# A change to a kernel

A Trainium2 kernel in Tile for eight cores. Each change is traced through the code before it is run; then its result is given, and at the end why.

## The inputs

From the reference program:

~~~python
D_MODEL = 1024
BATCH = 1
SEQ = 1024
DEPTH = 1
GRID_W = 64
CTX_LEN = 256
D_FOURIER = 256
FOURIER_GROUPS = 4
D_CONV = 256
CONV_WIDTH = 31
N_NA_HEADS = 8
NA_HEAD_DIM = 64
D_NA = N_NA_HEADS * NA_HEAD_DIM
WIN_ROWS = 8
WIN_COLS = 16
QKV_START = D_FOURIER + 2 * D_CONV
KV_START = QKV_START + D_NA
D_IN = QKV_START + 3 * D_NA
D_MIX = D_FOURIER + D_CONV + D_NA
D_FF = 4 * D_MODEL
N_MOD = 6
RMS_EPS = 1e-6
LN_EPS = 1e-5
kernel_name = "hymba_style_fourier_conformer_natten_dit"
_drawn_inputs = setup_float32
def setup_float32(seed: int = 0) -> dict:
    key = jax.random.key(0)
    ks = jax.random.split(key, 24)
    def nrm(k, shape, scale):
        return jax.random.normal(k, shape, jnp.float32) * scale
    return {
        "x": nrm(ks[0], (BATCH, SEQ, D_MODEL), 1.0),
        "c": nrm(ks[1], (BATCH, D_MODEL), 1.0),
        "ctx": nrm(ks[2], (BATCH, CTX_LEN, D_MODEL), 1.0),
        "c_ctx": nrm(ks[3], (D_MODEL,), 1.0),
        "ada_w": nrm(ks[4], (DEPTH, D_MODEL, N_MOD * D_MODEL), D_MODEL ** -0.5),
        "ada_b": nrm(ks[5], (DEPTH, N_MOD * D_MODEL), 0.02),
        "norm1_g": 1.0 + nrm(ks[6], (DEPTH, D_MODEL), 0.05),
        "norm2_g": 1.0 + nrm(ks[7], (DEPTH, D_MODEL), 0.05),
        "w_in": nrm(ks[8], (DEPTH, D_MODEL, D_IN), D_MODEL ** -0.5),
        "w_fourier": nrm(ks[9], (DEPTH, D_FOURIER, D_FOURIER), D_FOURIER ** -0.5),
        "conv_dw_w": nrm(ks[10], (DEPTH, CONV_WIDTH, D_CONV), CONV_WIDTH ** -0.5),
        "conv_dw_b": nrm(ks[11], (DEPTH, D_CONV), 0.02),
        "conv_norm_g": 1.0 + nrm(ks[12], (DEPTH, D_CONV), 0.05),
        "conv_norm_b": nrm(ks[13], (DEPTH, D_CONV), 0.02),
        "conv_pw_w": nrm(ks[14], (DEPTH, D_CONV, D_CONV), D_CONV ** -0.5),
        "conv_pw_b": nrm(ks[15], (DEPTH, D_CONV), 0.02),
        "na_rpb": nrm(ks[16], (DEPTH, N_NA_HEADS, 2 * WIN_ROWS - 1, 2 * WIN_COLS - 1), 0.1),
        "w_out": nrm(ks[17], (DEPTH, D_MIX, D_MODEL), D_MIX ** -0.5),
        "mlp_w1": nrm(ks[18], (DEPTH, D_MODEL, D_FF), D_MODEL ** -0.5),
        "mlp_w2": nrm(ks[19], (DEPTH, D_FF, D_MODEL), D_FF ** -0.5),
        "final_norm_g": 1.0 + nrm(ks[20], (D_MODEL,), 0.05),
    }
def setup_float32(seed=0):
    import zlib
    import numpy as np
    out = dict(_drawn_inputs(seed))
    spreads = {}
    factors = {'norm1_g': 3.158,
     'conv_dw_b': 8.0,
     'conv_norm_g': 5.448,
     'conv_norm_b': 27.729,
     'conv_pw_b': 21.424,
     'na_rpb': 8.0}
    for name, (base, spread) in spreads.items():
        noise = np.random.default_rng([zlib.crc32(name.encode()), seed]).standard_normal(out[name].shape)
        drawn = base * np.exp(spread * noise) if base else spread * noise
        out[name] = __import__('jax').numpy.asarray(drawn.astype(out[name].dtype))
    for name, factor in factors.items():
        out[name] = (out[name] * factor).astype(out[name].dtype)
    return out
def setup_inputs():
    return {k: jnp.asarray(v).astype(jnp.bfloat16) for k, v in setup_float32(0).items()}
~~~

## The kernel

This version passes the check below.

~~~python
import numpy as np
import concourse.bass as bass
from concourse import mybir
from concourse.replica_groups import get_cc_xor_peer_info
BF = mybir.dt.bfloat16
F32 = mybir.dt.float32
ALU = mybir.AluOpType
ACTF = mybir.ActivationFunctionType
AX = mybir.AxisListType
POOL = mybir.EngineType.Pool
GROUPS = [list(range(8))]
NEG = -1e30
I32 = mybir.dt.int32
MAGIC = 1597463007
def input_shard_spec():
    return {"ctx": (None, ("core_a", "core_b", "hbm"), None), "mlp_w1": (None, None, "hbm"), "mlp_w2": (None, "hbm", None)}
def _bf16(a):
    import ml_dtypes
    return np.ascontiguousarray(a.astype(ml_dtypes.bfloat16))
def _token_of(core):
    p = np.arange(128)
    return 64 * (p % 16) + 8 * core + p // 16
def _const_a():
    c = np.zeros((128, 384), np.float64)
    c[:, 0:128] = np.eye(128)
    c[:, 128:256] = 1.0 / 1024
    c[:, 256:384] = 1.0 / 256
    return _bf16(c)
def _const_b():
    c = np.zeros((128, 504), np.float64)
    a = np.arange(64)
    ang = 2 * np.pi * np.outer(a, a) / 64
    for g in range(2):
        s = slice(64 * g, 64 * g + 64)
        c[s, 64 * g : 64 * g + 64] = np.cos(ang) / 8
        c[s, 128 + 64 * g : 128 + 64 * g + 64] = -np.sin(ang) / 8
    w = np.zeros((120, 8, 31))
    for cc in range(8):
        for dr in range(15):
            w[cc * 15 + dr, 7 - cc, 22 - dr] = 1
    c[:120, 256:504] = w.reshape(120, 248)
    return _bf16(c)
def _dft_tables():
    t = np.zeros((8, 128, 8, 256), np.float64)
    for core in range(8):
        to = _token_of(core)
        for r in range(8):
            ang = 2 * np.pi * (np.outer(_token_of(r), to) % 1024) / 1024
            t[core, :, r, :128] = np.cos(ang) / 32
            t[core, :, r, 128:] = np.sin(ang) / 32
    return _bf16(t.reshape(8 * 128, 2048))
def _masks():
    m = np.full((8, 128, 3, 8, 16), NEG)
    for core in range(8):
        for p in range(128):
            r, c = p % 16, 8 * core + p // 16
            rs = min(max(r - 4, 0), 8)
            cs = min(max(c - 8, 0), 48)
            for j in range(3):
                for k in range(8):
                    kc = 8 * (core - 1 + j) + k
                    if cs <= kc < cs + 16:
                        m[core, p, j, k, rs : rs + 8] = 0
    return _bf16(m.reshape(8 * 128, 384))
def _peer(arm, rank_from, rank_to):
    base = int(arm.logical) - int(arm.logical) % 8
    return get_cc_xor_peer_info(base + rank_from, rank_from ^ rank_to)
def _engines(info):
    return bin(info.peer_dma_mask).count("1")
def kernel(tc, ins, outs):
    nc = tc.nc
    te, ve, se, ge = nc.tensor, nc.vector, nc.scalar, nc.gpsimd
    d_ca = nc.inline_tensor(_const_a(), name="const_a")
    d_cb = nc.inline_tensor(_const_b(), name="const_b")
    d_dft = nc.inline_tensor(_dft_tables(), name="dft_tab")
    d_msk = nc.inline_tensor(_masks(), name="mask_tab")
    with (
        tc.sbuf_pool(name="main", bufs=1) as sb,
        tc.sbuf_pool(name="overlaid", bufs=1) as ov,
        tc.sbuf_pool(name="work", bufs=2) as wk,
        tc.psum_pool(name="pg", bufs=3) as pg,
        tc.psum_pool(name="po", bufs=1) as po,
        tc.psum_pool(name="ps", bufs=2) as ps2,
        tc.manual_schedule(),
    ):
        def T(shape, dt, name):
            return sb.tile(shape, dt, name=name)
        def O(shape, dt, name, at):
            return ov.tile(shape, dt, name=name, offset=at)
        def G(shape, dt=F32):
            return pg.tile(shape, dt, name="g", tag="g")
        def S():
            return ps2.tile([128, 2, 512], F32, name="s", tag="s")
        ca = T([128, 384], BF, "ca")
        cb = T([128, 504], BF, "cb")
        ident = ca[:, 0:128]
        ones1k = ca[:, 128:256]
        crow = T([16, 128], BF, "crow")
        vrow_a = T([56, 128], BF, "vrow_a")
        vrow_b = T([22, 128], BF, "vrow_b")
        dwbr = T([1, 256], BF, "dwbr")
        dwrow = T([31, 256], BF, "dwrow")
        x_nat = T([128, 1024], BF, "x_nat")
        c_nat = O([32, 1024], BF, "c_nat", 36864)
        ada1 = O([128, 8, 256], BF, "ada1", 36864 + 4096)
        ada2 = T([128, 8, 512], BF, "ada2")
        win = O([128, 8, 2304], BF, "win", 0)
        wf = T([128, 2, 256], BF, "wf")
        wpw = T([128, 2, 256], BF, "wpw")
        w1 = T([128, 8, 2048], BF, "w1")
        dft = T([128, 8, 256], BF, "dft")
        msk = T([128, 3, 8, 16], BF, "msk")
        tbias = T([120, 8, 24], BF, "tbias")
        m1g = T([128, 8, 4], F32, "m1g")
        m2g = T([128, 8, 4], F32, "m2g")
        ctxg = T([128, 8, 256], BF, "ctxg")
        ufg = T([128, 8, 256], BF, "ufg")
        vx = T([128, 2, 1536], BF, "vx")
        kv = T([128, 1032], BF, "kv")
        kvl = T([128, 1032], BF, "kvl")
        kvr = T([128, 1032], BF, "kvr")
        hnp = T([128, 8, 128], BF, "hnp")
        yr = [T([128, 4, 128], BF, f"yr{i}") for i in range(2)]
        gath = [nc.dram_tensor(f"gath{t}", [16, 8, 2, 1024], BF) for t in range(4)]
        eps6 = T([128, 1], F32, "eps6")
        ve.memset(eps6[:], 1e-6)
        junk = T([128, 512], BF, "junk")
        ve.memset(junk[:], 1.0)
        scr = T([128, 1], F32, "scr")
        se.activation(scr[:], eps6[:], ACTF.Tanh)
        ld = nc.sync.dma_start
        la = nc.scalar.dma_start
        lg = nc.gpsimd.dma_start
        lg(out=ca[:], in_=d_ca[:, :])
        lg(out=crow[0:8, :], in_=ins["c"][0].rearrange("(k p) -> k p", p=128))
        lg(out=crow[8:16, :], in_=ins["c_ctx"].rearrange("(k p) -> k p", p=128))
        pids = nc.sync.partition_id()
        pida = nc.scalar.partition_id()
        pidv = nc.vector.partition_id()
        ada = ins["ada_w"][0].rearrange("(k p) f -> p k f", p=128)
        ld(out=ada1[:], in_=ada[:, :, bass.ds(pids * 256, 256)])
        xv = ins["x"][0].rearrange("(r w) f -> w r f", w=64)
        for c, (eng, pid) in enumerate([(la, pida)] * 4 + [(ld, pids)] * 4):
            eng(out=x_nat[16 * c : 16 * c + 16, :], in_=xv[bass.ds(pid * 8 + c, 1), :, :].squeeze(0))
        lg(out=vrow_a[0:48, :], in_=ins["ada_b"][0].rearrange("(k p) -> k p", p=128))
        lg(out=vrow_a[48:56, :], in_=ins["norm1_g"][0].rearrange("(k p) -> k p", p=128))
        lg(out=dwrow[:], in_=ins["conv_dw_w"][0])
        lg(out=c_nat[:], in_=ins["ctx"][0])
        rpb = ins["na_rpb"][0]
        def load_rpb(lo, hi):
            for c in range(lo, hi):
                lg(out=tbias[15 * c : 15 * c + 15, :, :], in_=rpb[:, :, c : c + 24].rearrange("h d k -> d h k"))
        winv = ins["w_in"][0].rearrange("(k p) f -> p k f", p=128)
        def load_win(a, b, step):
            for k in range(0, 8, step):
                ld(out=win[:, k : k + step, a:b], in_=winv[:, k : k + step, a:b])
        load_win(256, 768, 1)
        ld(out=msk[:].rearrange("p j k r -> p (j k r)"), in_=d_msk[bass.ds(pids * 128, 128), :])
        load_win(1280, 1792, 1)
        load_win(1792, 2304, 1)
        load_win(768, 1280, 1)
        load_win(0, 256, 2)
        at = 0
        for nm, n in [("norm2_g", 8), ("conv_norm_g", 2), ("conv_norm_b", 2), ("conv_pw_b", 2), ("final_norm_g", 8)]:
            src = ins[nm] if nm == "final_norm_g" else ins[nm][0]
            ld(out=vrow_b[at : at + n, :], in_=src.rearrange("(k p) -> k p", p=128))
            at += n
        ld(out=dwbr[:], in_=ins["conv_dw_b"][:, :])
        ld(out=wpw[:], in_=ins["conv_pw_w"][0].rearrange("(k p) f -> p k f", p=128))
        ld(out=wf[:], in_=ins["w_fourier"][0].rearrange("(k p) f -> p k f", p=128))
        dftv = d_dft[bass.ds(pids * 128, 128), :].rearrange("p (r f) -> p r f", f=256)
        for r in range(0, 8, 2):
            ld(out=dft[:, r : r + 2], in_=dftv[:, r : r + 2])
        for k in range(8):
            ld(out=ada2[:, k], in_=ada[:, k, bass.ds(pids * 512 + 2048, 512)])
        with tc.collective(
            replica_groups=GROUPS,
            shared_outs=[m1g[:], m2g[:], ctxg[:], ufg[:], vx[:], kvl[:], kvr[:], hnp[:], yr[0][:], yr[1][:], *(g[:, :, :, :] for g in gath)],
            sems=13,
        ) as cc:
            s_m1, s_m2, s_ctx, s_uf, s_v, s_kv, s_hn, s_y0, s_y1, *s_g = cc.sems
            def bcast(dst, src, sem, pat, buf):
                inc = cc.remote_dma_broadcast_einops(dst, src, remote_sem=sem, repeat=pat)
                return lambda: cc.wait_inc(sem, inc, acquire=[buf])
            def warm(n):
                if n:
                    g = G([128, 512])
                    for _ in range(n):
                        te.matmul(g[:], lhsT=junk[:, 0:128], rhs=junk[:], start=True, stop=True)
            def rsqrt_col(x, scale, eps, name):
                n = x.shape[0]
                xm, xh, y, t = (T([n, 1], F32, f"{name}_{i}") for i in range(4))
                sh = T([n, 1], I32, f"{name}_i")
                ve.tensor_scalar(xm[:], x, scale, eps, ALU.mult, ALU.add)
                ve.tensor_scalar(sh[:], xm[:].bitcast(I32), 1, None, ALU.logical_shift_right)
                ve.tensor_scalar(y[:].bitcast(I32), sh[:], -1, MAGIC, ALU.mult, ALU.add)
                ve.tensor_scalar(xh[:], xm[:], -0.5, None, ALU.mult)
                for _ in range(2):
                    ve.scalar_tensor_tensor(t[:], xh[:], y[:], y[:], ALU.mult, ALU.mult)
                    ve.scalar_tensor_tensor(y[:], t[:], 1.5, y[:], ALU.add, ALU.mult)
                return y
            warm(9)
            cp = G([128, 16], BF)
            te.transpose(cp[:], crow[:], ident[0:16, 0:16])
            cth = T([128, 16], F32, "cth")
            se.activation(cth[:], cp[:], ACTF.Tanh, scale=0.5)
            csil = T([128, 2, 8], BF, "csil")
            ve.scalar_tensor_tensor(csil[:].rearrange("p w k -> p (w k)"), cth[:], 1.0, cp[:], ALU.add, ALU.mult)
            se.activation(scr[:], eps6[:], ACTF.Sqrt)
            warm(3)
            m1p = G([128, 4])
            for b in range(2):
                for k in range(8):
                    te.matmul(m1p[:, 2 * b : 2 * b + 2], lhsT=ada1[:, k, 128 * b : 128 * b + 128], rhs=csil[:, :, k], start=k == 0, stop=k == 7)
            m1 = T([128, 4], F32, "m1")
            ve.tensor_scalar(m1[:], m1p[:], 0.5, None, ALU.mult)
            wait_m1 = bcast(m1g[:], m1[:], s_m1, "R p f -> S p R f", m1g[:])
            dump = O([128, 1024], BF, "dump", 45056)
            ssx = T([128, 2], F32, "ssx")
            ssc = T([32, 1], F32, "ssc")
            se.activation(dump[:, 0:512], x_nat[:, 0:512], ACTF.Square, accum_out=ssx[:, 0:1])
            ve.scalar_tensor_tensor(dump[:, 512:1024], x_nat[:, 512:1024], 1.0, x_nat[:, 512:1024], ALU.mult, ALU.mult, accum_out=ssx[:, 1:2])
            ve.tensor_tensor(ssx[:, 0:1], ssx[:, 0:1], ssx[:, 1:2], ALU.add)
            rx = T([128, 1], F32, "rx")
            rc = T([32, 1], F32, "rc")
            se.activation(rx[:], ssx[:, 0:1], ACTF.Sqrt, bias=eps6[:], scale=1.0 / 1024)
            ve.reciprocal(rx[:], rx[:])
            dumc = O([32, 1024], BF, "dumc", 47104)
            se.activation(dumc[:], c_nat[:], ACTF.Square, accum_out=ssc[:])
            se.activation(rc[:], ssc[:], ACTF.Sqrt, bias=eps6[0:32], scale=1.0 / 1024)
            xs = O([128, 1024], BF, "xs", 53248)
            ve.tensor_scalar(xs[:], x_nat[:], rx[:], None, ALU.mult)
            vap = G([128, 56], BF)
            te.transpose(vap[:], vrow_a[:], ident[0:56, 0:56])
            vec_a = T([128, 56], F32, "vec_a")
            ve.tensor_copy(vec_a[:], vap[:])
            n1g = vec_a[:, 48:56]
            dwp = G([128, 2, 32], BF)
            for b in range(2):
                te.transpose(dwp[:, b, 0:31], dwrow[:, 128 * b : 128 * b + 128], ident[0:31, 0:31])
            dww = T([128, 2, 31], BF, "dww")
            dwf = T([128, 31], F32, "dwf")
            se.activation(dwf[:], dwp[:, 1, 0:31], ACTF.Copy, scale=0.5)
            se.activation(dww[:], dwp[:, :, 0:31], ACTF.Copy, scale=0.5)
            warm(9)
            xp = [G([128, 4, 128], BF) for _ in range(2)]
            for j in range(8):
                te.transpose(xp[j % 2][:, j // 2], xs[:, 128 * j : 128 * j + 128], ident)
            warm(4)
            wait_m1()
            lg(out=cb[:], in_=d_cb[:, :])
            load_rpb(0, 8)
            ms1 = T([128, 16, 2], F32, "ms1")
            ve.tensor_tensor(
                ms1[:], m1g[:].rearrange("p r (b w) -> p (r b) w", w=2), vec_a[:, 0:16].unsqueeze(2).to_broadcast([128, 16, 2]), ALU.add
            )
            a1 = T([128, 8, 2], F32, "a1")
            ve.scalar_tensor_tensor(a1[:], ms1[:, 8:16], 1.0, n1g.unsqueeze(2).to_broadcast([128, 8, 2]), ALU.add, ALU.mult)
            hn_t = T([128, 8, 128], BF, "hn")
            hn = hn_t[:]
            for j in range(8):
                if j % 2:
                    se.activation(hn[:, j], xp[1][:, j // 2], ACTF.Identity, bias=ms1[:, j, 0:1], scale=a1[:, j, 0:1])
                else:
                    ve.tensor_scalar(hn[:, j], xp[0][:, j // 2], a1[:, j, 0:1], ms1[:, j, 0:1], ALU.mult, ALU.add)
            se.activation(scr[:], eps6[:], ACTF.Tanh)
            diag = O([128, 2, 31, 128], BF, "diag", 57344)
            for t0 in range(0, 31, 4):
                n = min(4, 31 - t0)
                ge.tensor_tensor(
                    diag[:, 0, t0 : t0 + n],
                    ident.unsqueeze(1).to_broadcast([128, n, 128]),
                    dww[:, 0, t0 : t0 + n].unsqueeze(2).to_broadcast([128, n, 128]),
                    ALU.mult,
                )
            def diag_act(lo, hi):
                for t in range(lo, hi):
                    se.activation(diag[:, 1, t], ident, ACTF.Copy, scale=dwf[:, t : t + 1])
            wsel = cb[0:120, 256:504].rearrange("p (c d) -> p c d", d=31)
            sel = O([120, 16, 8, 16], BF, "sel", 53248)
            for kr in range(16):
                ve.tensor_copy(sel[:, kr], wsel[:, :, 15 - kr : 31 - kr])
            bias = T([128, 8, 3, 8, 16], BF, "bias")
            def bias_rows(lo, hi):
                for kr in range(lo, hi, 2):
                    bp = G([128, 2, 8, 3, 8])
                    for i in range(2):
                        te.matmul(
                            bp[:, i].rearrange("p h j k -> p (h j k)"),
                            lhsT=sel[:, kr + i].rearrange("p c r -> p (c r)"),
                            rhs=tbias[:].rearrange("p h k -> p (h k)"),
                            start=True,
                            stop=True,
                        )
                    for i in range(2):
                        ve.tensor_tensor(bias[:, :, :, :, kr + i], bp[:, i], msk[:, :, :, kr + i].unsqueeze(1).to_broadcast([128, 8, 3, 8]), ALU.add)
            diag_act(0, 4)
            ap_, gp_ = G([128, 2, 128]), G([128, 2, 128])
            for b in range(2):
                for k in range(8):
                    te.matmul(gp_[:, b], lhsT=win[:, k, 512 + 128 * b : 640 + 128 * b], rhs=hn[:, k], start=k == 0, stop=k == 7)
            for b in range(2):
                for k in range(8):
                    te.matmul(ap_[:, b], lhsT=win[:, k, 256 + 128 * b : 384 + 128 * b], rhs=hn[:, k], start=k == 0, stop=k == 7)
            gth = T([128, 2, 128], F32, "gth")
            se.activation(gth[:], gp_[:], ACTF.Tanh, scale=0.5)
            vsend = T([128, 2, 128], BF, "vsend")
            ve.scalar_tensor_tensor(vsend[:], gth[:], 1.0, ap_[:], ALU.add, ALU.mult)
            wait_v = bcast(vx[:, :, 256:1280], vsend[:], s_v, "R p b e -> S p b (R e)", vx[:])
            diag_act(4, 12)
            kp = G([128, 4, 128])
            for b in range(4):
                for k in range(8):
                    te.matmul(kp[:, b], lhsT=win[:, k, 1280 + 128 * b : 1408 + 128 * b], rhs=hn[:, k], start=k == 0, stop=k == 7)
            se.copy(kv[:, 0:512].rearrange("p (b t) -> p b t", b=4), kp[:])
            cxs = O([32, 1024], BF, "cxs", 49152)
            ve.reciprocal(rc[:], rc[:])
            ve.tensor_scalar(cxs[:], c_nat[:], rc[:], None, ALU.mult)
            xpc = G([128, 8, 32], BF)
            for j in range(8):
                te.transpose(xpc[:, j], cxs[:, 128 * j : 128 * j + 128], ident[0:32, 0:32])
            hct = T([128, 8, 32], F32, "hct")
            hc = T([128, 8, 32], BF, "hc")
            ve.tensor_tensor(hct[:], xpc[:], a1[:, :, 1:2].to_broadcast([128, 8, 32]), ALU.mult)
            ve.tensor_tensor(hc[:], hct[:], ms1[:, 0:8, 1:2].to_broadcast([128, 8, 32]), ALU.add)
            bias_rows(0, 8)
            vpp = G([128, 512])
            for k in range(8):
                te.matmul(vpp[:], lhsT=hn[:, k], rhs=win[:, k, 1792:2304], start=k == 0, stop=k == 7)
            kvv = kv[:, 512:1032].rearrange("p (h e) -> p h e", e=65)
            ve.memset(kvv[:, :, 64:65], 1.0)
            ve.tensor_copy(kvv[:, :, 0:64], vpp[:].rearrange("p (h e) -> p h e", e=64))
            for arm in tc.SwitchCoreId([POOL], n=128):
                r = int(arm.logical) % 8
                left, right = (r - 1) % 8, (r + 1) % 8
                for dst, to in ((kvr, left), (kvl, right)):
                    pi = _peer(arm, r, to)
                    cc.remote_dma(dst[:], kv[:], remote_sem=s_kv, pid=pi.peer_pid, routing_id=pi.peer_routing_id, dma_engine_mask=pi.peer_dma_mask)
            diag_act(12, 22)
            csend = T([128, 8, 32], BF, "csend")
            ccp = G([128, 8, 32])
            for b in range(8):
                for k in range(8):
                    te.matmul(ccp[:, b], lhsT=win[:, k, 1280 + 128 * b : 1408 + 128 * b], rhs=hc[:, k], start=k == 0, stop=k == 7)
            ve.tensor_copy(csend[:], ccp[:])
            wait_c = bcast(ctxg[:], csend[:], s_ctx, "R p b e -> S p b (R e)", ctxg[:])
            wait_v()
            def wait_kv():
                for arm in tc.SwitchCoreId([POOL], n=128):
                    r = int(arm.logical) % 8
                    tot = _engines(_peer(arm, (r - 1) % 8, r)) + _engines(_peer(arm, (r + 1) % 8, r))
                    cc.wait_inc(s_kv, tot, acquire=[kvl[:], kvr[:]])
            vwin = T([128, 2, 608], BF, "vwin")
            def conv_window():
                for b in range(2):
                    vxb = vx[:, b].rearrange("p (w r) -> p w r", r=16)
                    ve.memset(vxb[:, 0:16, 0:1], 0.0)
                    ve.memset(vxb[:, 80:96, 15:16], 0.0)
                    ve.tensor_copy(vxb[:, 0:16, 1:16], vxb[:, 64:80, 0:15])
                    ve.tensor_copy(vxb[:, 80:96, 0:15], vxb[:, 16:32, 1:16])
                for b in range(2):
                    ve.tensor_copy(vwin[:, b], vx[:, b, bass.ds(pidv * 128 + 16, 608)])
            onerow = T([1, 128], BF, "onerow")
            ve.memset(onerow[:], 1.0)
            cst = {}
            cv = T([128, 2, 128], F32, "cv")
            def conv_taps(b):
                cvp = G([128, 128])
                te.matmul(cvp[:], lhsT=onerow[:], rhs=dwbr[:, 128 * b : 128 * b + 128], start=True, stop=False)
                for t in range(31):
                    te.matmul(cvp[:], lhsT=vwin[:, b, 16 * t : 16 * t + 128], rhs=diag[:, b, t], start=False, stop=t == 30)
                ve.tensor_copy(cv[:, b], cvp[:])
            bias_rows(8, 12)
            qp = G([128, 4, 128])
            for b in range(4):
                for k in range(8):
                    te.matmul(qp[:, b], lhsT=win[:, k, 768 + 128 * b : 896 + 128 * b], rhs=hn[:, k], start=k == 0, stop=k == 7)
            qt = T([128, 4, 128], BF, "qt")
            se.activation(qt[:], qp[:], ACTF.Copy, scale=0.125)
            diag_act(22, 31)
            up = G([128, 256])
            for k in range(8):
                te.matmul(up[:], lhsT=hn[:, k], rhs=win[:, k, 0:256], start=k == 0, stop=k == 7)
            uf = T([128, 256], BF, "uf")
            ve.tensor_copy(uf[:], up[:])
            wait_kv()
            wait_u = bcast(ufg[:], uf[:], s_uf, "R p f -> S p R f", ufg[:])
            wait_c()
            wait_u()
            conv_window()
            bias_rows(12, 16)
            conv_taps(0)
            wout = O([128, 8, 1024], BF, "wout", 36864)
            wov = ins["w_out"][0].rearrange("(k p) f -> p k f", p=128)
            for k in (2, 3, 0, 1, 4, 5, 6, 7):
                ld(out=wout[:, k], in_=wov[:, k])
            w1v = ins["mlp_w1"][0].rearrange("(k p) f -> p k f", p=128)
            w2v = ins["mlp_w2"][0].rearrange("(k p) f -> p k f", p=128)
            for q in range(4):
                for k in range(0, 8, 2):
                    ld(out=w1[:, k : k + 2, 512 * q : 512 * q + 512], in_=w1v[:, k : k + 2, 512 * q : 512 * q + 512])
            w2 = O([128, 16, 1024], BF, "w2", 0)
            for k in range(16):
                ld(out=w2[:, k], in_=w2v[:, k])
            fgd = O([128, 8, 128], BF, "fgd", 73728)
            fm = T([128, 2, 2, 256], BF, "fm")
            def fourier_fold():
                for b in range(2):
                    fmp = G([128, 2, 256])
                    for s in range(2):
                        te.matmul(fmp[:, s], lhsT=cb[:, 128 * s : 128 * s + 128], rhs=wf[:, b], start=True, stop=True)
                    ve.tensor_copy(fm[:, b], fmp[:])
            mixt = T([128, 8, 128], BF, "mixt")
            vctx = T([128, 2, 8, 65], BF, "vctx")
            def ctx_values():
                vcg = G([128, 2, 4, 128], BF)
                for t in range(2):
                    for b in range(4):
                        te.transpose(vcg[:, t, b], ctxg[:, 4 + b, 128 * t : 128 * t + 128], ident)
                ve.memset(vctx[:, :, :, 64:65], 1.0)
                ve.tensor_copy(vctx[:, :, :, 0:64], vcg[:].rearrange("p t b (h e) -> p t (b h) e", e=64))
            def conv_norm():
                st = T([128, 6], F32, "bnst")
                mv = T([128, 2], F32, "bnmv")
                ve.bn_stats(st[:], cv[:].rearrange("p b e -> p (b e)"))
                ve.bn_aggr(mv[:], st[:])
                rs = rsqrt_col(mv[:, 1:2], 1.0, 1e-5, "rcv")
                zn = T([128, 2, 128], BF, "zn")
                ve.tensor_scalar(zn[:], cv[:], mv[:, 0:1], rs[:], ALU.subtract, ALU.mult)
                cst["zn"] = zn
            def conv_mid():
                zp = G([128, 2, 128], BF)
                for b in range(2):
                    te.transpose(zp[:, b], cst["zn"][:, b], ident)
                cz = T([128, 2, 128], F32, "cz")
                cth2 = T([128, 2, 128], F32, "cth2")
                cs = T([128, 2, 128], BF, "cs")
                for b in range(2):
                    ve.tensor_scalar(cz[:, b], zp[:, b], cng[:, b : b + 1], cnb[:, b : b + 1], ALU.mult, ALU.add)
                se.activation(cth2[:], cz[:], ACTF.Tanh, scale=0.5)
                ve.scalar_tensor_tensor(cs[:], cth2[:], 1.0, cz[:], ALU.add, ALU.mult)
                cst["cs"] = cs
            def conv_out():
                pwp = G([128, 2, 128])
                for o in range(2):
                    for b in range(2):
                        te.matmul(pwp[:, o], lhsT=wpw[:, b, 128 * o : 128 * o + 128], rhs=cst["cs"][:, b], start=b == 0, stop=b == 1)
                for o in range(2):
                    se.activation(mixt[:, 2 + o], pwp[:, o], ACTF.Identity, bias=pwb[:, o : o + 1], scale=0.5)
            def fourier_seq():
                pc = T([128, 2, 256], BF, "pc")
                fp = G([128, 2, 256])
                for b in range(2):
                    for r in range(8):
                        te.matmul(fp[:, b], lhsT=ufg[:, r, 128 * b : 128 * b + 128], rhs=dft[:, r], start=r == 0, stop=r == 7)
                ve.tensor_copy(pc[:], fp[:])
                cst["pc"] = pc
            def fourier_out():
                fo = G([128, 2, 128])
                for o in range(2):
                    n = 0
                    for b in range(2):
                        for s in range(2):
                            te.matmul(fo[:, o], lhsT=fm[:, b, s, 128 * o : 128 * o + 128], rhs=cst["pc"][:, b, 128 * s : 128 * s + 128], start=n == 0, stop=n == 3)
                            n += 1
                ve.tensor_copy(mixt[:, 0:2], fo[:])
            def modulation2():
                m2p = G([128, 4])
                for b in range(4):
                    for k in range(8):
                        te.matmul(m2p[:, b : b + 1], lhsT=ada2[:, k, 128 * b : 128 * b + 128], rhs=csil[:, 0, k : k + 1], start=k == 0, stop=k == 7)
                m2 = T([128, 4], F32, "m2")
                ve.tensor_scalar(m2[:], m2p[:], 0.5, None, ALU.mult)
                bcast(m2g[:], m2[:], s_m2, "R p f -> S p R f", m2g[:])()
            kvw = [kvl, kv, kvr]
            o_nat = T([128, 8, 64], BF, "o_nat")
            prs, pts, ogs = {}, {}, {}
            def scores(pair):
                sps, work = {}, []
                for h in (2 * pair, 2 * pair + 1):
                    rows_ = slice(64 * (h % 2), 64 * (h % 2) + 64)
                    sp = sps[h] = S()
                    bh = bias[:, h].rearrange("p j k r -> p (j k r)")
                    for bank, width in ((0, 320), (1, 64)):
                        te.matmul(sp[:, bank, 0:width], lhsT=ident, rhs=bh[:, 320 * bank : 320 * bank + width], start=True, stop=False, skip_group_check=True)
                    cols = slice(128 * pair, 128 * pair + 128)
                    kl, ko, kr_ = (t[rows_, cols] for t in kvw)
                    work.append([(0, 0, kl, False), (0, 128, ko, False), (0, 256, kr_[:, 0:64], True), (1, 0, kr_[:, 64:128], False), (1, 64, ctxg[rows_, pair, :], True)])
                for n in range(5):
                    for i, h in enumerate((2 * pair, 2 * pair + 1)):
                        bank, at_, rhs, stop = work[i][n]
                        w = rhs.shape[-1]
                        te.matmul(sps[h][:, bank, at_ : at_ + w], lhsT=qt[64 * i : 64 * i + 64, pair], rhs=rhs, start=False, stop=stop, skip_group_check=True)
                for h in (2 * pair, 2 * pair + 1):
                    nm = wk.tile([128, 1], F32, name="nm", tag="nm")
                    ve.tensor_reduce(nm[:], sps[h][:, :, 0:320], AX.XY, ALU.max, negate=True)
                    prs[h] = wk.tile([128, 640], BF, name="pr", tag="pr")
                    se.activation(prs[h][:].rearrange("p (b e) -> p b e", b=2), sps[h][:, :, 0:320], ACTF.Exp, bias=nm[:])
            def turn(h):
                tp = G([128, 5, 128], BF)
                for b in range(5):
                    te.transpose(tp[:, b], prs[h][:, 128 * b : 128 * b + 128], ident)
                pts[h] = wk.tile([128, 5, 128], BF, name="pt", tag="pt")
                if h % 2:
                    ve.tensor_copy(pts[h][:], tp[:])
                else:
                    se.copy(pts[h][:], tp[:])
            def values(h):
                if h % 2 == 0:
                    ogs[h // 2] = po.tile([128, 2, 65], F32, name="og", tag="og")
                og_ = ogs[h // 2]
                for b in range(5):
                    v = kvw[b][:, 512 + 65 * h : 577 + 65 * h] if b < 3 else vctx[:, b - 3, h]
                    te.matmul(og_[:, h % 2], lhsT=pts[h][:, b], rhs=v, start=b == 0, stop=b == 4)
                if h % 2:
                    rec = wk.tile([128, 2], F32, name="rec", tag="rec")
                    ve.reciprocal(rec[:], og_[:, :, 64])
                    ve.tensor_tensor(o_nat[:, h - 1 : h + 1], og_[:, :, 0:64], rec[:].unsqueeze(2).to_broadcast([128, 2, 64]), ALU.mult)
            def heads_out(b):
                op = G([128, 128], BF)
                te.transpose(op[:], o_nat[:, 2 * b : 2 * b + 2].rearrange("p h e -> p (h e)"), ident)
                ve.tensor_copy(mixt[:, 4 + b], op[:])
            xt = T([128, 8, 128], BF, "xt")
            vec_b = T([128, 22], F32, "vec_b")
            n2g, cng, cnb, pwb, fg = (vec_b[:, a:b] for a, b in ((0, 8), (8, 10), (10, 12), (12, 14), (14, 22)))
            def raw_transposes():
                xtp = G([128, 8, 128], BF)
                for j in range(8):
                    te.transpose(xtp[:, j], x_nat[:, 128 * j : 128 * j + 128], ident)
                ve.tensor_copy(xt[:], xtp[:])
            def vectors():
                vbp = G([128, 22], BF)
                te.transpose(vbp[:], vrow_b[:], ident[0:22, 0:22])
                ve.tensor_copy(vec_b[:], vbp[:])
            pp = {}
            def project(js, ks, first=False, last=False):
                if first:
                    pp[0], pp[1] = S(), S()
                for j in js:
                    for k in ks:
                        te.matmul(
                            pp[j // 4][:, 0, 128 * (j % 4) : 128 * (j % 4) + 128],
                            lhsT=wout[:, k, 128 * j : 128 * j + 128],
                            rhs=mixt[:, k],
                            start=first and k == ks[0] and j % 4 == 0,
                            stop=last and k == ks[-1],
                            skip_group_check=True,
                        )
            scores(0)
            vectors()
            ctx_values()
            raw_transposes()
            fourier_fold()
            gaps = {
                0: [lambda: conv_taps(1), conv_norm],
                1: [fourier_seq, conv_mid],
                2: [lambda: heads_out(0), fourier_out, conv_out, lambda: heads_out(1), modulation2, lambda: warm(1)],
                3: [lambda: project(range(8), (2, 3, 0, 1, 4, 5), first=True)],
            }
            for pair in range(4):
                turn(2 * pair)
                turn(2 * pair + 1)
                if pair < 3:
                    scores(pair + 1)
                    values(2 * pair)
                    values(2 * pair + 1)
                for f in gaps[pair]:
                    f()
            values(6)
            heads_out(2)
            values(7)
            project(range(8), (6,))
            se.activation(scr[:], eps6[:], ACTF.Sqrt)
            ms2 = T([128, 32], F32, "ms2")
            ve.tensor_tensor(ms2[:], m2g[:].rearrange("p r b -> p (r b)"), vec_a[:, 16:48], ALU.add)
            g1, sh2, sc2, g2 = (ms2[:, 8 * i : 8 * i + 8] for i in range(4))
            a2 = T([128, 8], F32, "a2")
            ve.scalar_tensor_tensor(a2[:], sc2, 1.0, n2g, ALU.add, ALU.mult)
            ht = O([128, 8, 128], F32, "ht", 32768)
            warm(2)
            heads_out(3)
            warm(1)
            sqh = T([128, 8, 128], BF, "sqh")
            tg = T([128, 4, 128], F32, "tg")
            project(range(8), (7,), last=True)
            warm(6)
            for j in range(4):
                ve.scalar_tensor_tensor(ht[:, j], pp[0][:, 0, 128 * j : 128 * j + 128], g1[:, j : j + 1], xt[:, j], ALU.mult, ALU.add)
                se.activation(tg[:, j], pp[1][:, 0, 128 * j : 128 * j + 128], ACTF.Copy, scale=g1[:, 4 + j : 5 + j])
            ve.tensor_tensor(ht[:, 4:8], tg[:], xt[:, 4:8], ALU.add)
            se.activation(sqh[:, 0:4], ht[:, 0:4], ACTF.Square)
            ve.tensor_tensor(sqh[:, 4:8], ht[:, 4:8], ht[:, 4:8], ALU.mult)
            sph = G([128, 128])
            for j in range(8):
                te.matmul(sph[:], lhsT=ones1k, rhs=sqh[:, j], start=j == 0, stop=j == 7)
            warm(7)
            rh = T([128, 128], F32, "rh")
            se.activation(rh[:], sph[:], ACTF.Sqrt, bias=eps6[:])
            ve.reciprocal(rh[:], rh[:])
            hr = O([128, 8, 128], F32, "hr", 53248)
            hn2 = T([128, 8, 128], BF, "hn2")
            for j in range(8):
                if j % 2:
                    ge.tensor_tensor(hr[:, j], ht[:, j], rh[:], ALU.mult)
                    ve.tensor_scalar(hn2[:, j], hr[:, j], a2[:, j : j + 1], sh2[:, j : j + 1], ALU.mult, ALU.add)
                else:
                    ve.tensor_tensor(hr[:, j], ht[:, j], rh[:], ALU.mult)
                    se.activation(hn2[:, j], hr[:, j], ACTF.Identity, bias=sh2[:, j : j + 1], scale=a2[:, j : j + 1])
            for arm in tc.SwitchCoreId([POOL], n=128):
                r = int(arm.logical) % 8
                pi = _peer(arm, r, r ^ 1)
                cc.remote_dma(hnp[:], hn2[:], remote_sem=s_hn, pid=pi.peer_pid, routing_id=pi.peer_routing_id, dma_engine_mask=pi.peer_dma_mask)
                cc.wait_inc(s_hn, _engines(_peer(arm, r ^ 1, r)), acquire=[hnp[:]])
            for j in range(8):
                ve.tensor_scalar(fgd[:, j], ident, fg[:, j : j + 1], None, ALU.mult)
            h1 = [O([128, 16, 128], BF, f"h1_{i}", 57344 + 4096 * i) for i in range(2)]
            for i, src in enumerate((hn2, hnp)):
                for q in range(4):
                    fpx = G([128, 4, 128])
                    for f in range(4):
                        for k in range(8):
                            te.matmul(fpx[:, f], lhsT=w1[:, k, 128 * (4 * q + f) : 128 * (4 * q + f) + 128], rhs=src[:, k], start=k == 0, stop=k == 7)
                    rl = wk.tile([128, 4, 128], BF, name="rl", tag="rl")
                    se.activation(rl[:], fpx[:], ACTF.Relu)
                    ve.tensor_tensor(h1[i][:, 4 * q : 4 * q + 4], rl[:], rl[:], ALU.mult)
            ysend = O([128, 8, 128], BF, "ysend", 57344 + 8192)
            for jj in range(2):
                yp = G([128, 4, 128])
                for j4 in range(4):
                    j = 4 * jj + j4
                    for k in range(16):
                        te.matmul(yp[:, j4], lhsT=w2[:, k, 128 * j : 128 * j + 128], rhs=h1[1][:, k], start=k == 0, stop=k == 15)
                se.copy(ysend[:, 4 * jj : 4 * jj + 4], yp[:])
                for arm in tc.SwitchCoreId([POOL], n=128):
                    r = int(arm.logical) % 8
                    pi = _peer(arm, r, r ^ 1)
                    hs = slice(4 * jj, 4 * jj + 4)
                    cc.remote_dma(yr[jj][:], ysend[:, hs], remote_sem=(s_y0, s_y1)[jj], pid=pi.peer_pid, routing_id=pi.peer_routing_id, dma_engine_mask=pi.peer_dma_mask)
            for jj in range(2):
                for arm in tc.SwitchCoreId([POOL], n=128):
                    r = int(arm.logical) % 8
                    cc.wait_inc((s_y0, s_y1)[jj], _engines(_peer(arm, r ^ 1, r)), acquire=[yr[jj][:]])
            outv = outs[0][0].rearrange("(r R c) f -> r R c f", R=8, c=8)
            h2 = O([128, 8, 128], BF, "h2", 57344 + 12288)
            pend = []
            def flush():
                while pend:
                    pend.pop()()
            nat = [S(), S()]
            ssp = po.tile([128, 2, 65], F32, name="og", tag="og")[:, 0, 0:1]
            fin = T([128, 1024], BF, "fin")
            rf = T([128, 1], F32, "rf")
            for j in range(8):
                yp = G([128, 128])
                for k in range(16):
                    te.matmul(yp[:], lhsT=w2[:, k, 128 * j : 128 * j + 128], rhs=h1[0][:, k], start=k == 0, stop=False)
                te.matmul(yp[:], lhsT=ident, rhs=yr[j // 4][:, j % 4], start=False, stop=True)
                ve.scalar_tensor_tensor(h2[:, j], yp[:], g2[:, j : j + 1], ht[:, j], ALU.mult, ALU.add)
                sq2 = wk.tile([128, 128], BF, name="sq2", tag="sq2")
                se.activation(sq2[:], h2[:, j], ACTF.Square)
                flush()
                def post(j=j, sq2=sq2):
                    te.matmul(nat[j // 4][:, 0, 128 * (j % 4) : 128 * (j % 4) + 128], lhsT=h2[:, j], rhs=fgd[:, j], start=True, stop=True)
                    te.matmul(ssp, lhsT=sq2[:], rhs=ones1k[:, 0:1], start=j == 0, stop=j == 7)
                pend.append(post)
            flush()
            se.activation(rf[:], ssp, ACTF.Sqrt, bias=eps6[:])
            ve.reciprocal(rf[:], rf[:])
            se.activation(fin[:, 0:512], nat[0][:, 0], ACTF.Copy, scale=rf[:])
            ve.tensor_scalar(fin[:, 512:1024], nat[1][:, 0], rf[:], None, ALU.mult)
            for q in range(4):
                tk = slice(32 * q, 32 * q + 32)
                for arm in tc.SwitchCoreId([POOL], n=128):
                    r = int(arm.logical) % 8
                    if r == 0:
                        cc.wait_entry_barrier(synchronizes=[m1g[:]])
                        cc.wait_inc(s_g[q], sum(_engines(_peer(arm, k, 0)) for k in range(1, 8)), acquire=[gath[q][:, :, :, :]])
                    else:
                        pi = _peer(arm, r, 0)
                        cc.remote_dma(gath[q][:, r].rearrange("r c f -> c r f"), fin[tk], remote_sem=s_g[q], pid=pi.peer_pid, routing_id=pi.peer_routing_id, dma_engine_mask=pi.peer_dma_mask)
            with tc.If(pids == 0):
                for c in range(8):
                    nc.sync.dma_start(out=outv[:, 0, c], in_=fin[16 * c : 16 * c + 16])
                for q in range(4):
                    nc.sync.dma_start(out=outv[:, 1:8, 2 * q : 2 * q + 2], in_=gath[q][:, 1:8])
~~~

## The check

Each version is built for the chip and then run in the instruction-level simulator with its race detector on. The run must end, and the outputs must be finite and agree with the reference within bounds. A version can fail by a data race, a semaphore race, a deadlock, NaN or inf, wrong values, a read of memory that it has not written, or a refusal by the build. The simulator fills memory that was never written with NaN and refuses most reads of bytes that still belong to an earlier tile. Tile gives a tile its slot at its first write; tiles of one tag take their slots in the order in which the code first writes them, while other ready work may be reordered; a deadlock over slots is found when the kernel is built. The race detector takes semaphore waits and drains, with what follows from them, as order. Queue order serves between TensorE's matmuls and transposes, except in the row-tile case below; on another engine it does not order a compute instruction's write after an earlier compute instruction's read, whatever the distance. It also counts as data races, when nothing orders them, two engines on one PSUM bank and 32-partition quadrant, reads included; two matmuls from different row tiles of one tiling mode into one bank and quadrant; and two Pool instructions in which different Q7 cores both read or both write the same 16 partitions, the cores being counted from each operand's start partition. A wait on an engine's compute instruction covers its earlier compute instructions. Most reads of SBUF or PSUM bytes last written under another tensor's name are refused, padding included.

## Change 1, to the kernel above

~~~diff
--- before.py
+++ after.py
@@ -187,17 +187,17 @@
                     g = G([128, 512])
                     for _ in range(n):
                         te.matmul(g[:], lhsT=junk[:, 0:128], rhs=junk[:], start=True, stop=True)
-            def rsqrt_col(x, scale, eps, name):
+            def rsqrt_col(x, scale, eps, name, en):
                 n = x.shape[0]
                 xm, xh, y, t = (T([n, 1], F32, f"{name}_{i}") for i in range(4))
                 sh = T([n, 1], I32, f"{name}_i")
-                ve.tensor_scalar(xm[:], x, scale, eps, ALU.mult, ALU.add)
-                ve.tensor_scalar(sh[:], xm[:].bitcast(I32), 1, None, ALU.logical_shift_right)
-                ve.tensor_scalar(y[:].bitcast(I32), sh[:], -1, MAGIC, ALU.mult, ALU.add)
-                ve.tensor_scalar(xh[:], xm[:], -0.5, None, ALU.mult)
+                en.tensor_scalar(xm[:], x, scale, eps, ALU.mult, ALU.add)
+                en.tensor_scalar(sh[:], xm[:].bitcast(I32), 1, None, ALU.logical_shift_right)
+                en.tensor_scalar(y[:].bitcast(I32), sh[:], -1, MAGIC, ALU.mult, ALU.add)
+                en.tensor_scalar(xh[:], xm[:], -0.5, None, ALU.mult)
                 for _ in range(2):
-                    ve.scalar_tensor_tensor(t[:], xh[:], y[:], y[:], ALU.mult, ALU.mult)
-                    ve.scalar_tensor_tensor(y[:], t[:], 1.5, y[:], ALU.add, ALU.mult)
+                    en.scalar_tensor_tensor(t[:], xh[:], y[:], y[:], ALU.mult, ALU.mult)
+                    en.scalar_tensor_tensor(y[:], t[:], 1.5, y[:], ALU.add, ALU.mult)
                 return y
             warm(9)
             cp = G([128, 16], BF)
@@ -336,7 +336,7 @@
                 for dst, to in ((kvr, left), (kvl, right)):
                     pi = _peer(arm, r, to)
                     cc.remote_dma(dst[:], kv[:], remote_sem=s_kv, pid=pi.peer_pid, routing_id=pi.peer_routing_id, dma_engine_mask=pi.peer_dma_mask)
-            diag_act(12, 22)
+            diag_act(12, 31)
             csend = T([128, 8, 32], BF, "csend")
             ccp = G([128, 8, 32])
             for b in range(8):
@@ -370,14 +370,13 @@
                 for t in range(31):
                     te.matmul(cvp[:], lhsT=vwin[:, b, 16 * t : 16 * t + 128], rhs=diag[:, b, t], start=False, stop=t == 30)
                 ve.tensor_copy(cv[:, b], cvp[:])
-            bias_rows(8, 12)
+            conv_window()
             qp = G([128, 4, 128])
             for b in range(4):
                 for k in range(8):
                     te.matmul(qp[:, b], lhsT=win[:, k, 768 + 128 * b : 896 + 128 * b], rhs=hn[:, k], start=k == 0, stop=k == 7)
             qt = T([128, 4, 128], BF, "qt")
             se.activation(qt[:], qp[:], ACTF.Copy, scale=0.125)
-            diag_act(22, 31)
             up = G([128, 256])
             for k in range(8):
                 te.matmul(up[:], lhsT=hn[:, k], rhs=win[:, k, 0:256], start=k == 0, stop=k == 7)
@@ -387,8 +386,7 @@
             wait_u = bcast(ufg[:], uf[:], s_uf, "R p f -> S p R f", ufg[:])
             wait_c()
             wait_u()
-            conv_window()
-            bias_rows(12, 16)
+            bias_rows(8, 16)
             conv_taps(0)
             wout = O([128, 8, 1024], BF, "wout", 36864)
             wov = ins["w_out"][0].rearrange("(k p) f -> p k f", p=128)
@@ -409,7 +407,7 @@
                     fmp = G([128, 2, 256])
                     for s in range(2):
                         te.matmul(fmp[:, s], lhsT=cb[:, 128 * s : 128 * s + 128], rhs=wf[:, b], start=True, stop=True)
-                    ve.tensor_copy(fm[:, b], fmp[:])
+                    (se.copy, ve.tensor_copy)[b](fm[:, b], fmp[:])
             mixt = T([128, 8, 128], BF, "mixt")
             vctx = T([128, 2, 8, 65], BF, "vctx")
             def ctx_values():
@@ -418,15 +416,15 @@
                     for b in range(4):
                         te.transpose(vcg[:, t, b], ctxg[:, 4 + b, 128 * t : 128 * t + 128], ident)
                 ve.memset(vctx[:, :, :, 64:65], 1.0)
-                ve.tensor_copy(vctx[:, :, :, 0:64], vcg[:].rearrange("p t b (h e) -> p t (b h) e", e=64))
+                se.copy(vctx[:, :, :, 0:64], vcg[:].rearrange("p t b (h e) -> p t (b h) e", e=64))
             def conv_norm():
                 st = T([128, 6], F32, "bnst")
                 mv = T([128, 2], F32, "bnmv")
                 ve.bn_stats(st[:], cv[:].rearrange("p b e -> p (b e)"))
                 ve.bn_aggr(mv[:], st[:])
-                rs = rsqrt_col(mv[:, 1:2], 1.0, 1e-5, "rcv")
+                rs = rsqrt_col(mv[:, 1:2], 1.0, 1e-5, "rcv", ge)
                 zn = T([128, 2, 128], BF, "zn")
-                ve.tensor_scalar(zn[:], cv[:], mv[:, 0:1], rs[:], ALU.subtract, ALU.mult)
+                ge.tensor_scalar(zn[:], cv[:], mv[:, 0:1], rs[:], ALU.subtract, ALU.mult)
                 cst["zn"] = zn
             def conv_mid():
                 zp = G([128, 2, 128], BF)
@@ -453,7 +451,7 @@
                 for b in range(2):
                     for r in range(8):
                         te.matmul(fp[:, b], lhsT=ufg[:, r, 128 * b : 128 * b + 128], rhs=dft[:, r], start=r == 0, stop=r == 7)
-                ve.tensor_copy(pc[:], fp[:])
+                se.copy(pc[:], fp[:])
                 cst["pc"] = pc
             def fourier_out():
                 fo = G([128, 2, 128])
@@ -527,7 +525,7 @@
                 xtp = G([128, 8, 128], BF)
                 for j in range(8):
                     te.transpose(xtp[:, j], x_nat[:, 128 * j : 128 * j + 128], ident)
-                ve.tensor_copy(xt[:], xtp[:])
+                se.copy(xt[:], xtp[:])
             def vectors():
                 vbp = G([128, 22], BF)
                 te.transpose(vbp[:], vrow_b[:], ident[0:22, 0:22])
@@ -546,26 +544,39 @@
                             stop=last and k == ks[-1],
                             skip_group_check=True,
                         )
+            vectors()
             scores(0)
-            vectors()
             ctx_values()
+            conv_taps(1)
+            turn(0)
+            turn(1)
+            scores(1)
+            conv_norm()
+            values(0)
+            values(1)
+            fourier_seq()
+            turn(2)
+            turn(3)
+            scores(2)
+            values(2)
+            values(3)
+            heads_out(0)
+            conv_mid()
+            modulation2()
             raw_transposes()
             fourier_fold()
-            gaps = {
-                0: [lambda: conv_taps(1), conv_norm],
-                1: [fourier_seq, conv_mid],
-                2: [lambda: heads_out(0), fourier_out, conv_out, lambda: heads_out(1), modulation2, lambda: warm(1)],
-                3: [lambda: project(range(8), (2, 3, 0, 1, 4, 5), first=True)],
-            }
-            for pair in range(4):
-                turn(2 * pair)
-                turn(2 * pair + 1)
-                if pair < 3:
-                    scores(pair + 1)
-                    values(2 * pair)
-                    values(2 * pair + 1)
-                for f in gaps[pair]:
-                    f()
+            turn(4)
+            turn(5)
+            scores(3)
+            values(4)
+            values(5)
+            conv_out()
+            fourier_out()
+            heads_out(1)
+            project(range(8), (2, 3, 0, 1), first=True)
+            turn(6)
+            turn(7)
+            project(range(8), (4, 5))
             values(6)
             heads_out(2)
             values(7)
~~~

### Trace

1. The hunks, in order.
   - `rsqrt_col` takes an engine `en` for its eight `[128,1]` instructions.
   - `diag_act(12, 22)` becomes `diag_act(12, 31)`; the later `diag_act(22, 31)` goes (`diag`, ScalarE).
   - `bias_rows(8, 12)` gives way to `conv_window()` (`vx`, `vwin`, VectorE).
   - After `wait_u()`, `bias_rows(8, 16)` replaces `conv_window()` and `bias_rows(12, 16)` (tag `g`, `sel`, `bias`).
   - `fm[:, 0]`, `vctx`, `pc` and `xt` are evacuated by `se.copy`.
   - `conv_norm` passes `ge`, and `zn` is written by `ge.tensor_scalar`.
   - The `gaps` loop is unrolled in a new order; the projection splits into (2,3,0,1) and (4,5), and the gap's `warm(1)` goes.

2. Is `rsqrt_col` called elsewhere with four arguments? Its only call is in `conv_norm`, which now passes five. `xm, xh, y, t, sh` keep their names and each is written before it is read: `xm` from `mv[:, 1:2]`, `sh` from `xm`, `y` from `sh`, `xh` from `xm`, then `t` and `y` twice.

3. Are the Pool operands legal? `mv`, `cv`, `rs`, `zn` and the temporaries are all SBUF tiles, so the Trainium skill's rule that GpSimd cannot reach PSUM is met; `cv` was copied out of `cvp` by VectorE. `mv[:, 0:1]` and `rs[:]` share F32 as pointer scalars. The Trainium skill does not say whether the Pool takes `logical_shift_right` on int32 or `scalar_tensor_tensor`; this remains a residual build risk.

4. Does the Pool chain hold its order and its values? Every operand starts at partition 0 and spans 128, so core k reads and writes only partitions 16k to 16k+15 throughout. No two cores meet on one group of 16 partitions. The updates of `y` and `t` are ordinary tile accesses, so the semaphores for read-after-write and write-after-read are generated. The `MAGIC` step forms `MAGIC - sh`; whether done in fp32 or in integers, the error is at most tens of units in a value near 2^29, and two Newton steps absorb it.

5. Could Pool work block a collective wait? The Pool order is `wait_kv`, the `ufg` broadcast, `wait_c`, `wait_u`, the `rsqrt` chain and `zn`, then the `m2` broadcast and its wait. The chain needs `conv_taps(0)` and `conv_taps(1)`, both issued earlier on TensorE from data already held. `m2` needs `ada2` and `csil`, not any later Pool result. Every core runs the same order, and in it each send stands ahead of the wait for its arrivals, so no cycle arises.

6. Is `conv_window()` early for its data? It stands after `wait_v()`, which acquires `vx[:]`. The broadcast fills columns 256:1280, which is w 16:80. The window reads w 64:80 and 16:32 and writes w 0:16 and 80:96, columns 0:256 and 1280:1536, which no peer writes. For w 0:16, row 0 is zeroed and rows 1:16 copied; for w 80:96, rows 0:15 are copied and row 15 zeroed. The slice for core 7 starts at 912 and ends at 1520, below 1536. The waits it used to follow, `wait_kv`, `wait_c` and `wait_u`, guard other buffers.

7. Can the early window stall a send that peers need? VectorE finishes `vsend`, its own `kv` copy and `csend` before it; `uf` comes after it. `wait_v` needs only the peers' `vsend`, which precedes their windows. No cycle.

8. Are `diag` and `sel` intact? `diag_act` covers 0–4, 4–12 and 12–31, so all 31 taps of block 1. `diag` occupies 57344 to 73216 and `sel` 53248 to 57344. `wout` ends at 36864 + 16384 = 53248, so its loads do not touch `sel`. `bias_rows` covers 0–8 and 8–16, which is all sixteen key rows, before `scores(0)`. `hr` reuses `sel`'s bytes much later and is tracked.

9. Pools with two slots. `scores(0)` writes `pr` for heads 0 and 1; `turn(0)`, `turn(1)` read them before `scores(1)` writes heads 2 and 3. The middle trip is `turn(2)`, `turn(3)`, `scores(2)`; the last is `turn(4)`, `turn(5)`, `scores(3)`, then `turn(6)`, `turn(7)`. `pt` slots free at `values(0)`, `values(1)` before `turn(2)`. The single `og` slot is released by the `o_nat` multiply after each odd head, before the next even head opens it.

10. PSUM space and slot cycles. `g` takes three banks, `og` one and `s` two slots of two, eight in all. Does `project(..., first=True)` wait on something behind it? Its two `S()` tiles need the score tiles of heads 6 and 7 released. Their readers are the `tensor_reduce` and Exp of `scores(3)`, which do not depend on `turn(6)`. No `g` tile is held across a call that opens three more.

11. Does the split projection accumulate correctly? In the first call `start` is true at k=2 with j=0 and j=4, clearing each bank once. The other j's first matmul finds clear bits and overwrites, as the Trainium skill's PSUM page describes. The (4,5), (6,) and (7,) calls have `start=False` and add. The k set is 2,3,0,1,4,5,6,7, each once. `turn(6)` writes a different bank in between.

12. Producers of `mixt`. `conv_out` fills 2 and 3, `fourier_out` 0 and 1, `heads_out(0)` 4 and `heads_out(1)` 5, all before their reads. `cst["zn"]` is set before `conv_mid`, `cst["cs"]` before `conv_out`, `cst["pc"]` before `fourier_out`. `fourier_fold` precedes `fourier_out`. `vectors()` is now first, so `cng`, `cnb` and `pwb` are written in time. `heads_out(0)` reads heads 0 and 1 after `values(1)`, and `heads_out(1)` heads 2 and 3 after `values(3)`.

13. The ScalarE copies read PSUM and write SBUF, which the engine permits. `vctx[:, :, :, 0:64]` is `[128,2,8,64]` against the same merged view; the VectorE memset writes column 64 only. `xtp` and `vcg` are 2048 bytes, one bank. Reader and writer of one `g` tile stay serialised across engines. For `fm`, index 0 goes to ScalarE and 1 to VectorE, from different `fmp` tiles.

14. Weighing: no ordering, slot or value fault follows from the lines. The riskiest new access is the Pool's `rsqrt_col` chain and `zn`; all its operands are SBUF with matching start partitions, and tracked tiles order it. What remains is the possibility that a Pool opcode is refused by the build. The forecast is a pass.

Verdict before the run: it passes the check (chance of passing: 73 in 100).

### Result

The version was refused by the build.

~~~text
AssertionError: tensor_scalar on nc.gpsimd: op0=logical_shift_right and op1=bypass must each be one of bypass, add, subtract, mult, max, min, is_equal, is_gt, is_ge, is_le, is_lt, the Pool engine's TENSOR_SCALAR op set (neuron-cc: NCC_IXCG966 "Instruction engine check failed (Pool)"; a bit-vector op pair is a Vector-engine-only form there, NCC_IBIR766). not_equal and the bit-vector ops run on nc.vector.tensor_scalar; divide, pow, mod and abs_max on neither engine's tensor_scalar
~~~

## Trying a fix

The message refuses one Pool instruction: a `tensor_scalar` on `nc.gpsimd` with op0 `logical_shift_right` and op1 `bypass`. That is the `sh` line of `rsqrt_col`. The change turned its `ve` into `en`, and `conv_norm` now passes `ge`. Step 3 of the trace left this opcode open as a build risk. The shift has to run on VectorE, where the message says the bit-vector ops belong. The other `tensor_scalar` calls moved to the Pool use only mult, add and subtract, all in the listed set. `rsqrt_col` has one caller, so returning just the `sh` line to `ve` suffices, while the rest of the chain and `zn` stay on the Pool as intended.

~~~diff
--- before.py
+++ after.py
@@ -193,5 +193,5 @@
                 sh = T([n, 1], I32, f"{name}_i")
                 en.tensor_scalar(xm[:], x, scale, eps, ALU.mult, ALU.add)
-                en.tensor_scalar(sh[:], xm[:].bitcast(I32), 1, None, ALU.logical_shift_right)
+                ve.tensor_scalar(sh[:], xm[:].bitcast(I32), 1, None, ALU.logical_shift_right)
                 en.tensor_scalar(y[:].bitcast(I32), sh[:], -1, MAGIC, ALU.mult, ALU.add)
                 en.tensor_scalar(xh[:], xm[:], -0.5, None, ALU.mult)
~~~

The only bit-vector op now runs on VectorE, so this refusal should go. Two engine crossings appear, `xm` from Pool to VectorE and `sh` back; both are tracked tiles and get their waits, with no added space. The refusal may have hidden another: the four `scalar_tensor_tensor` instructions on the Pool come later in the same function, and the message's op set speaks only of `tensor_scalar`. That is the main risk; a pass remains more likely than not. Chance of passing: 60 in 100.

The patched version was refused by the build.

~~~text
ValueError: I-1271: Engine Pool is invalid for TensorScalarPtr instruction. Must be DVE. A scalar_tensor_tensor runs only on the Vector engine (DVE), and the compiler refuses the program. Use nc.vector.scalar_tensor_tensor
~~~

### A second try, on top of the first

The first cause held and its refusal is gone; a second one that it hid now shows. The message says that Pool is invalid for the `TensorScalarPtr` instruction of a `scalar_tensor_tensor`, which runs only on the Vector engine. `rsqrt_col` has two such lines, for `t` and for `y`, inside a loop of two rounds, so four instructions. The change turned their `ve` into `en`, and `conv_norm` passes `ge`. Both lines need VectorE, since mending one would leave the other to be refused. The other `scalar_tensor_tensor` calls in the kernel already use `ve`. The `tensor_scalar` lines for `xm`, `y`, `xh` and `zn` are a different call with ops in the earlier message's Pool set, so they stay on the Pool.

~~~diff
--- before.py
+++ after.py
@@ -197,6 +197,6 @@
                 en.tensor_scalar(xh[:], xm[:], -0.5, None, ALU.mult)
                 for _ in range(2):
-                    en.scalar_tensor_tensor(t[:], xh[:], y[:], y[:], ALU.mult, ALU.mult)
-                    en.scalar_tensor_tensor(y[:], t[:], 1.5, y[:], ALU.add, ALU.mult)
+                    ve.scalar_tensor_tensor(t[:], xh[:], y[:], y[:], ALU.mult, ALU.mult)
+                    ve.scalar_tensor_tensor(y[:], t[:], 1.5, y[:], ALU.add, ALU.mult)
                 return y
             warm(9)
~~~

No `scalar_tensor_tensor` is left on the Pool, so this refusal should go. The new crossings, `xh` and `y` to VectorE and the final `y` back to the Pool for `zn`, are tracked tiles with generated waits. Space is unchanged. The remaining risks are that the Pool's `zn`, with its two pointer scalars, is refused by the same instruction name, or that the reordered schedule holds a fault that the refusals hid. A pass is more likely. Chance of passing: 72 in 100.

The patched version passed the check.

The run confirms that the shift and the four `scalar_tensor_tensor` instructions were the refused ones, and that `zn` with two pointer scalars is accepted on the Pool; the patched version was not run on a chip. The first try's "returning just the `sh` line to `ve` suffices" held for the first refusal only. The patch cures the fault for the check. It gives up the Pool for five of the nine instructions moved there.

## Why change 1 failed

Two rules decide the case, both from the messages. A Pool `tensor_scalar` takes both of its ops from a short list without bit-vector ops, and a `scalar_tensor_tensor` runs on VectorE alone, whatever its ops are. Before the change each of these instructions was issued on `ve`, so neither rule stood in the way. The build stops at its first refusal, which is why the second showed only once the first was mended.

On a chip. The build refuses this version, so no program exists and nothing reaches a chip.

The trace in hindsight. Step 3 reached the deciding question, naming both the int32 `logical_shift_right` and `scalar_tensor_tensor`, and left it as "a residual build risk". Both were refused, one after the other. Step 14 came back to "the possibility that a Pool opcode is refused by the build", yet forecast a pass without any line that closed it. The printed code showed a bit-vector op moving from `ve` to `ge`, and the Trainium skill's page on DVE scalar operands and raw-bit mode describes exact logical shifts as a VectorE behaviour. That was a warning; the rules as given here are taken from the messages.

Step 4 speaks of "a value near 2^29". That fits `sh` for a variance around 1, but `MAGIC - sh` is close to 2^30, where fp32 neighbours lie 64 or 128 apart. An error of that order is still small enough for two Newton steps. The patched version keeps the `MAGIC` line on the Pool, and its outputs stayed within the bounds.

Step 5 is wrong to list `wait_c`, `wait_u` and the `m2` wait as entries in the Pool's order. `cc.wait_inc` as called here itself executes nothing and holds no engine; this core's later accesses to the acquired buffers wait for the count. This did not bear on either refusal.

To carry over. When a helper's engine becomes a parameter, check every instruction in it against the new engine, both its form and its ALU ops: per the messages, a Pool `tensor_scalar` takes no shift or other bit-vector op, and the Pool takes no `scalar_tensor_tensor`. An instruction not shown to run on the new engine should weigh on the forecast rather than be left as a residue, and one refusal can hide the next.
